# A change to a kernel

A Trainium2 kernel in raw Bass for eight cores. Each change is traced through the code before it is run; then its result is given, and at the end why.

## The inputs

From the reference program:

~~~python
D_MODEL = 2048
BATCH = 4
SEQ = 2048
DEPTH = 1
GRID_W = 64
CTX_LEN = 256
HEAD_DIM = 128
N_Q_HEADS = 12
N_KV_HEADS = 4
Q_PER_KV = N_Q_HEADS // N_KV_HEADS
N_FOURIER_GROUPS = 4
FOURIER_GROUP_DIM = 128
ATTN_WIDTH = N_Q_HEADS * HEAD_DIM
KV_WIDTH = N_KV_HEADS * HEAD_DIM
FOURIER_WIDTH = N_FOURIER_GROUPS * FOURIER_GROUP_DIM
IN_WIDTH = ATTN_WIDTH + 2 * KV_WIDTH + FOURIER_WIDTH
MIX_WIDTH = ATTN_WIDTH + FOURIER_WIDTH
D_FF = 4 * D_MODEL
Q_BLOCK = 128
ROPE_THETA = 10000.0
ROPE_AXIS_DIM = HEAD_DIM // 2
N_MOD = 6
EPS = 1e-6
kernel_name = "hybrid_gqa_fourier_dit_prefix_layer"
def setup_inputs(seed: int = 0) -> dict:
    key = jax.random.key(seed)
    ks = jax.random.split(key, 16)
    f32 = jnp.float32
    n = lambda k, shape, s: jax.random.normal(k, shape, f32) * s
    return {
        "x": n(ks[0], (BATCH, SEQ, D_MODEL), 1.0),
        "c": n(ks[1], (BATCH, D_MODEL), 1.0),
        "ctx": n(ks[2], (BATCH, CTX_LEN, D_MODEL), 1.0),
        "c_ctx": n(ks[3], (D_MODEL,), 1.0),
        "w_ada": n(ks[4], (DEPTH, D_MODEL, N_MOD * D_MODEL), D_MODEL ** -0.5),
        "b_ada": n(ks[5], (DEPTH, N_MOD * D_MODEL), 0.02),
        "norm1_g": 1.0 + n(ks[6], (DEPTH, D_MODEL), 0.02),
        "w_in": n(ks[7], (DEPTH, D_MODEL, IN_WIDTH), D_MODEL ** -0.5),
        "q_norm_g": 1.0 + n(ks[8], (DEPTH, HEAD_DIM), 0.02),
        "k_norm_g": 1.0 + n(ks[9], (DEPTH, HEAD_DIM), 0.02),
        "w_fourier": n(ks[10], (DEPTH, N_FOURIER_GROUPS, FOURIER_GROUP_DIM, FOURIER_GROUP_DIM), FOURIER_GROUP_DIM ** -0.5),
        "w_out": n(ks[11], (DEPTH, MIX_WIDTH, D_MODEL), MIX_WIDTH ** -0.5),
        "norm2_g": 1.0 + n(ks[12], (DEPTH, D_MODEL), 0.02),
        "w_mlp1": n(ks[13], (DEPTH, D_MODEL, D_FF), D_MODEL ** -0.5),
        "w_mlp2": n(ks[14], (DEPTH, D_FF, D_MODEL), D_FF ** -0.5),
        "final_norm_g": 1.0 + n(ks[15], (D_MODEL,), 0.02),
    }
~~~

## The kernel

This version passes the check below. Parts that the changes do not touch are left out, as marked.

~~~python
import numpy as np
from contextlib import ExitStack
import concourse.bass as bass
import concourse.mybir as mybir
from concourse.bass_utils import run_bass_kernel_spmd
F32 = mybir.dt.float32
BF16 = mybir.dt.bfloat16
ALU = mybir.AluOpType
AF = mybir.ActivationFunctionType
AX = mybir.AxisListType
D = 2048
SEQ = 2048
BATCH = 4
CTX = 256
NOWN = 1024
# ... lines 16 to 21 left out
KB = 1024
# ... lines 23 to 25 left out
NT = 18
# ... lines 27 to 30 left out
NQK = 42
QKU = [(t, 3) for t in range(NT)] + [(t, cb) for cb in range(3) for t in range(8)]
ADAORD = (2, 3, 5)
# ... lines 34 to 105 left out
def build_program():
    nc = bass.Bass("TRN2", target_bir_lowering=False)
    def din(name, shape, dt=F32):
        return nc.dram_tensor(name, list(shape), dt, kind="ExternalInput").ap()
# ... lines 110 to 117 left out
    g2col_d = din("g2col", [128, 16])
    w_in = din("w_in", [D, 3072])
    qkg_d = din("qkg", [128, 4, 128])
    wf_d = din("w_f", [4, 128, 128])
    w_out = din("w_out", [D, D])
    w1 = din("w1", [D, DFF])
    w2 = din("w2", [DFF, D])
    fg_d = din("fg_bc", [128, D])
    ident_d = din("ident", [128, 128])
    sel8_d = din("sel8", [128, 8])
    selr_d = din("selr", [128, 4, 128])
# ... lines 129 to 135 stand in the diff
    with ExitStack() as st:
        arena = st.enter_context(nc.sbuf_tensor("arena", [128, ARENA_BYTES // 4], F32))
        psum = st.enter_context(nc.psum_tensor("psum", [128, 4096], F32))
        def AV(off, nbytes, dt=F32):
            off, nbytes = int(off), int(nbytes)
            assert off % 4 == 0 and nbytes % 4 == 0 and off + nbytes <= ARENA_BYTES, (off, nbytes)
            a = arena[:, off // 4:(off + nbytes) // 4]
            if dt == BF16:
                a = a.bitcast(BF16)
            return a
        def PS(bank):
            return psum[:, bank * 512:(bank + 1) * 512]
        def PSB(bank):
            return psum[:, bank * 512:(bank + 1) * 512].bitcast(BF16)
        o = 0
        ident = AV(o, 256, BF16); o += 256
# ... lines 152 to 158 left out
        modcol = AV(o, 768).rearrange("p (m j r) -> p m j r", m=6, j=16); o += 768
        gs = AV(o, 192).rearrange("p (k j) -> p k j", k=3); o += 192
        stat = AV(o, 1408); o += 1408
        fcol = AV(o, 72); o += 72
        dcol = AV(o, 64); o += 64
        assert o <= 6.5 * KB
        base = 6.5 * KB
        WB = [AV(base, 16 * KB, BF16).rearrange("p (k n) -> p k n", k=16), AV(base + 16 * KB, 16 * KB, BF16).rearrange("p (k n) -> p k n", k=16)]
# ... lines 167 to 170 left out
        P0 = V0 + 18.5 * KB
        H0 = P0 + 16 * KB
        T0 = H0 + 72 * KB
# ... lines 174 to 176 left out
        PQ = AV(P0, 8 * KB, BF16).rearrange("p (v c n) -> p v c n", v=2, c=4)
        hT = AV(H0, 72 * KB, BF16).rearrange("p (t k n) -> p t k n", t=NT, k=16)
        XT = [AV(QT0 + i * 8 * KB, 8 * KB) for i in range(4)]
        XN = [AV(o_, 4 * KB, BF16) for o_ in (QT0 + 32 * KB, QT0 + 36 * KB, P0, P0 + 4 * KB)]
        JUNK1 = AV(T0 + 16 * KB, 4 * KB, BF16)
        MODROW1 = AV(QT0 + 40 * KB, 2 * KB)
        VT = [AV(QT0 + ((i + 4) % 8) * 4 * KB, 4 * KB, BF16).rearrange("p (k n) -> p k n", k=16) for i in range(8)]
# ... lines 184 to 197 stand in the diff
        SQ = AV(T0, 2 * KB)
        RA = [AV(T0 + 2 * KB + i * 2 * KB, 2 * KB) for i in range(2)]
        RB = [AV(T0 + 6 * KB + i * 2 * KB, 2 * KB) for i in range(2)]
        XB = [AV(T0 + 10 * KB + i * KB, KB, BF16) for i in range(3)]
        ROPE = [AV(T0 + 13 * KB + i * KB, KB).rearrange("p (a n) -> p a n", a=2) for i in range(7)]
        mixT = AV(H0, 32 * KB, BF16).rearrange("p (k n) -> p k n", k=16)
        FT = AV(H0 + 32 * KB, 16 * KB, BF16).rearrange("p (c a n) -> p c a n", c=4, a=2)
        PT = [AV(H0 + 48 * KB + i * 1536, 1536, BF16).rearrange("p (c n) -> p c n", c=2) for i in range(4)]
        ON = [AV(H0 + 54 * KB + i * 768, 768, BF16) for i in range(2)]
        ABT = [AV(H0 + 56 * KB + i * 2 * KB, 2 * KB, BF16).rearrange("p (a n) -> p a n", a=2) for i in range(2)]
        wcs = AV(H0 + 60 * KB, 2 * KB, BF16).rearrange("p (g d) -> p g d", g=8)
        cc_t = AV(H0 + 62 * KB, 512)
        sc_t = AV(H0 + 62 * KB + 512, 512)
# ... lines 211 to 217 stand in the diff
        WOF = AV(H0 + 32 * KB, 16 * KB, BF16).rearrange("p (k n) -> p k n", k=16)
        GT1 = AV(T0 + 4 * KB, 8 * KB)
        GT2 = AV(T0 + 12 * KB, 8 * KB)
        TMPE = [AV(E0 + i * 2 * KB, 2 * KB) for i in range(4)]
        JUNK2 = AV(T0, 4 * KB, BF16)
        XN2 = [AV(o_, 4 * KB, BF16) for o_ in (H0 + 48 * KB, H0 + 52 * KB, H0 + 60 * KB, E0 + 8 * KB)]
        h2T = mixT
        W2S0 = AV(H0 + 32 * KB, 16 * KB, BF16).rearrange("p (a n) -> p a n", a=4)
        W2S1 = AV(E0, 12 * KB, BF16).rearrange("p (a n) -> p a n", a=3)
        W2C = [[W2S0[:, j, :] for j in range(4)], [W2S1[:, j, :] for j in range(3)] + [AV(T0, 4 * KB, BF16)]]
        A2T = [AV(o_, 8 * KB, BF16).rearrange("p (j n) -> p j n", j=4) for o_ in (H0 + 64 * KB, T0 + 4 * KB)]
# ... lines 229 to 239 left out
        def sem(name):
            return st.enter_context(nc.semaphore(name))
        l_cc, l_cst, l_ident, l_qkg = sem('l_cc'), sem('l_cst'), sem('l_ident'), sem('l_qkg')
        l_xt = [sem('l_xt%d' % i) for i in range(4)]
        l_ada = [sem('l_ada%d' % i) for i in range(3)]
        l_adk = [sem('l_adk%d' % i) for i in range(3)]
        l_adb = [sem('l_adb%d' % i) for i in range(4)]
        l_wb = [sem('l_wb%d' % i) for i in range(2)]
        l_rope = [sem('l_rope%d' % i) for i in range(7)]
        l_ft, l_alt, l_four, l_selr, l_wof = sem('l_ft'), sem('l_alt'), sem('l_four'), sem('l_selr'), sem('l_wof')
        l_gt = [sem('l_gt%d' % i) for i in range(2)]
        l_acc = [sem('l_acc%d' % i) for i in range(8)]
        l_w2 = [sem('l_w2s%d' % i) for i in range(2)]
        l_fg, s_out = sem('l_fg'), sem('s_out')
        d_init, a_silu = sem('d_init'), sem('a_silu')
        a_xst, d_xn, p_xfl, d_xev = sem('a_xst'), sem('d_xn'), sem('p_xfl'), sem('d_xev')
# ... lines 256 to 262 stand in the diff
        p_adk, p_vp, d_vrow = sem('p_adk'), sem('p_vp'), sem('d_vrow')
        p_s, a_pt, p_pv, d_on = sem('p_s'), sem('a_pt'), sem('p_pv'), sem('d_on')
        p_b6, d_b6, p_b7, d_b7, p_adb = sem('p_b6'), sem('d_b6'), sem('p_b7'), sem('d_b7'), sem('p_adb')
        p_o, d_oacc = sem('p_o'), sem('d_oacc')
        a_n2, d_n2x, p_n2, d_n2e, a_n2e = sem('a_n2'), sem('d_n2x'), sem('p_n2'), sem('d_n2e'), sem('a_n2e')
# ... lines 268 to 293 stand in the diff
            for jb in range(4):
                ins = e.matmul(PS(bank)[32 * jb:32 * jb + 32, :], lhsT=STP[:, kc, :], rhs=slots[p % len(slots)][:, kc % 2, jb * 512:(jb + 1) * 512],
                               start=kc == 0, stop=kc == 15, skip_group_check=True)
            return ins
        def pe_select(e, bank, row):
            for q in range(4):
                ins = e.matmul(PS(bank)[:, q * 8:(q + 1) * 8], lhsT=row[:, q * 128:(q + 1) * 128], rhs=sel8, start=True, stop=True)
            return ins
        def pe_flip_x(e, t, b0):
            e.wait_ge(d_xn, t + 1)
            for half in range(2):
                if t == 2:
                    e.wait_ge(d_xev, half + 1)
                if t > 2:
                    e.wait_ge(d_xev, 2 * (t - 1) + half + 1)
                for k8 in range(8):
                    kc = half * 8 + k8
                    ins = e.transpose(out=PSB(b0 + half)[:, k8 * 128:(k8 + 1) * 128], in_=XN[t % 4][:, kc * 128:(kc + 1) * 128], identity=ident)
                ins.then_inc(p_xfl, 1)
        def pe_ada1(e, m, kc):
            if kc % 2 == 0:
                e.wait_ge(l_ada[(kc // 2) % 3], ada1_need(m, kc // 2))
            if kc == 0 and m == 0:
                e.wait_ge(d_modc, 1)
            ins = pe_modulation(e, m, kc, 7, ADA1, kc // 2)
            if kc % 2 or kc == 15:
                ins.then_inc(p_ada1, 1)
        def pe_tokens(e):
            e.wait_ge(a_silu, 1)
            for kc in range(14):
                pe_ada1(e, 1, kc)
            e.wait_ge(l_ident, 16)
            pe_flip_x(e, 0, 4)
            pe_flip_x(e, 1, 2)
            for kc in (14, 15):
                pe_ada1(e, 1, kc)
            e.wait_ge(d_mrow, 1)
            e.wait_ge(l_cst, 80)
# ... lines 332 to 339 stand in the diff
                if t >= 4:
                    e.wait_ge(a_vev, t - 3)
# ... lines 342 to 349 stand in the diff
                    kc += 2
        def pe_project_u(e, i, n):
            if n == 0:
                e.wait_ge(l_wb[1], 64)
# ... lines 354 to 356 left out
            elif n % 2 == 0:
                e.wait_ge(a_uf, UF_DONE[n // 2 - 2])
            else:
                e.wait_ge(d_pq, (3, 5)[n // 2 - 2])
            for k in range(16):
# ... lines 362 to 368 stand in the diff
                    pe_project_u(e, i, n)
                    if n in U_TICKS:
                        pe_ada1(e, 0, kc)
                        pe_ada1(e, 0, kc + 1)
                        kc += 2
        def pe_qk_flip(e, u, bank):
            if u in (16, 17):
                e.wait_ge(d_qctx, u - 15)
            else:
                e.wait_ge(g_xb, pool_adds(u))
            for h in range(4):
                ins = e.transpose(out=PSB(bank)[:, h * 128:(h + 1) * 128], in_=XB[u % 3][:, h * 128:(h + 1) * 128], identity=ident)
            return ins
        def pe_adk(e, tick):
            if tick < 16:
# ... lines 384 to 390 stand in the diff
            elif tick == 17:
                e.wait_ge(d_mrow, 3)
                pe_select(e, 7, MODROWK).then_inc(p_sel, 1)
        def pe_qk_unit(e, u, t, slot, ending):
            for k in range(16):
                ins = e.matmul(PS(bank_qk(u)), lhsT=hT[:, t, k, :], rhs=WB[slot][:, k, :], start=k == 0, stop=ending and k == 15)
            if ending:
# ... lines 398 to 463 stand in the diff
            if k == 1:
                e.wait_ge(a_ra, NQK)
                e.wait_ge(a_qev, NQK - 3)
# ... lines 467 to 470 left out
            for i in range(2):
                ch = pr * 2 + i
                ins = e.matmul(PS(b0 + i)[:, 0:GH * 128].rearrange("p (g n) -> p g n", g=GH), lhsT=kT[:, kh, ch * 128:(ch + 1) * 128],
# ... lines 474 to 489 left out
        def pe_ada2(e, what, m, a, t7):
            if what == 'mm':
# ... lines 492 to 494 left out
                if a % 2 == 0:
                    e.wait_ge(l_adb[i % 4], 16 * (i // 4 + 1))
# ... lines 497 to 506 left out
        def pe_fourier(e, what, x, g, c, t6):
# ... lines 508 to 522 left out
            elif what == 'x':
                e.wait_ge(l_alt, 16)
                e.matmul(PS(6), lhsT=EXT[:, g * 128:(g + 1) * 128], rhs=ALT[:, x * 512:(x + 1) * 512], start=False, stop=True).then_inc(p_b6, 1)
            else:
                if c == 0:
                    e.wait_ge(d_b6, t6)
                ab = ABT[(x * 4 + g) % 2]
                ins = e.matmul(PS(6), lhsT=wcs[:, 4 * c + g, :], rhs=ab[:, c, :], start=c == 0, stop=c == 1)
                if c == 1:
# ... lines 532 to 537 stand in the diff
                    pe_scores(e, k + 2)
                pe_values(e, k)
                for it, t6, t7 in PLAN[k]:
                    if it[0] == 'back':
                        if it[1] == NQK - 3:
                            e.wait_ge(a_qev, NQK - 3)
                        else:
                            e.wait_ge(d_b6, t6)
                        pe_qk_flip(e, it[1], 6).then_inc(p_b6, 1)
                    elif it[0] == 'vb':
                        e.wait_ge(d_vrow, 1)
# ... lines 549 to 551 left out
                        e.matmul(PS(7), lhsT=SELR[:, it[1], :], rhs=VROW, start=True, stop=True).then_inc(p_b7, 1)
# ... lines 553 to 562 left out
        def pe_n2flip(e, g, kps):
            for kp in kps:
                bank = 4 + kp % 4
# ... lines 566 to 596 left out
        def pe_mlp_up(e, b, j, tgs):
            if j == 0 and tgs[0] == 0:
                e.wait_ge(l_wb[b % 2], 16 * (6 + b // 2) + 48 * (b % 2))
# ... lines 600 to 615 left out
        def pe_mlp_down(e, idx, bs, t, cp):
            js = [(b, j) for b in bs for j in range(4)]
            b0 = 4 + (idx % 2) * 2
            for n, (b, j) in enumerate(js):
# ... lines 620 to 622 left out
                for ci in range(2):
                    cb = cp * 2 + ci
# ... lines 625 to 660 left out
        def act_v(e, t):
            e.wait_ge(p_v, t + 1)
            e.copy(out=V1[:, t, :, 0:128], in_=PS(t % 4).rearrange("p (h d) -> p h d", h=NKV)).then_inc(a_vev, 1)
        def act_tokens(e):
            e.wait_ge(l_cc, 16)
            e.wait_ge(d_init, 1)
# ... lines 667 to 676 left out
        def act_shift(e, kc):
            v = hT[:, 0:8, kc, :]
            e.activation(out=v, in_=v, func=AF.Identity, bias=modcol[:, 0, kc, 0:1], scale=1.0).then_inc(a_sh, 1)
        def act_fourier_input(e):
            for c in range(4):
# ... lines 682 to 686 left out
                if c >= 2:
                    e.wait_ge(d_pq, (3, 5)[c - 2])
                e.copy(out=UF[c % 2], in_=PS(bank_u(n))).then_inc(a_uf, 1)
                if c % 2 == 0:
                    e.mul(out=UF[2], in_=PS(bank_u(n)), mul=fcol[:, c * 4 + 2:c * 4 + 3]).then_inc(a_uf, 1)
        def act_qk_scale(e, u):
# ... lines 693 to 700 left out
            ins.then_inc(a_ra, 1)
        def act_qk(e):
            for u, (t, cb) in enumerate(QKU):
                c = st12(u)
                e.wait_ge(p_qk, u + 1)
                if u == 0:
                    e.wait_ge(d_modc, 2)
# ... lines 708 to 711 left out
                    act_qk_scale(e, u - 1)
                if u >= 3:
                    v = u - 3
# ... lines 715 to 736 stand in the diff
                src = psum[:, b0 * 512:(b0 + 2) * 512].rearrange("p (c n) -> p c n", c=2)[:, :, 0:GH * 128]
                e.activation(out=PT[k % 4], in_=src, func=AF.Exp, scale=SCALE).then_inc(a_pt, 1)
        def act_n2flip(e, g, kps):
            for kp in kps:
# ... lines 741 to 743 left out
                e.activation(out=h2T[:, kc, g * 512:(g + 1) * 512], in_=PSB(4 + kp % 4)[:, 512:1024], func=AF.Identity,
                             scale=gs[:, 2, kc:kc + 1], bias=modcol[:, 3, kc, 0:1]).then_inc(a_n2e, 1)
        def act_output(e):
            e.wait_ge(d_b7, N7)
            e.wait_ge(d_gs, 3)
# ... lines 749 to 794 left out
        def dve_norm_x(e, t):
# ... lines 796 to 799 left out
            e.tensor_scalar(out=XN[t % 4], in0=XT[t % 4], scalar1=col(c + 2), scalar2=None, op0=ALU.mult).then_inc(d_xn, 1)
        def dve_flip_x(e, t, b0):
            k = 1 if t >= 16 else 0
            for half in range(2):
                e.wait_ge(p_xfl, 2 * t + half + 1)
                e.tensor_tensor(out=hT[:, t, half * 8:(half + 1) * 8, :], in0=PSB(b0 + half).rearrange("p (k n) -> p k n", k=8),
                                in1=gs[:, k, half * 8:(half + 1) * 8].unsqueeze(2).to_broadcast([128, 8, 128]), op=ALU.mult).then_inc(d_xev, 1)
        def dve_columns(e, m, bank, done):
            e.tensor_tensor(out=modcol[:, m].rearrange("p (j q) r -> p q j r", q=4), in0=PS(bank)[:, 0:32].rearrange("p (q j r) -> p q j r", q=4, j=4),
                            in1=bcol[:, m].rearrange("p (j q) -> p q j", q=4).unsqueeze(3).to_broadcast([128, 4, 4, 2]), op=ALU.add).then_inc(done, 1)
        def dve_gs(e, k, m, r, gcol):
            e.scalar_tensor_tensor(out=gs[:, k, :], in0=modcol[:, m, :, r], scalar=1.0, in1=gcol, op0=ALU.add, op1=ALU.mult).then_inc(d_gs, 1)
        def dve_tokens(e):
            e.memset(STP, 0.0).then_inc(d_init, 1)
# ... lines 814 to 823 stand in the diff
            e.tensor_copy(out=MODROW1, in_=PS(7)).then_inc(d_mrow, 1)
            e.wait_ge(p_sel, 1)
            e.wait_ge(l_cst, 80)
            dve_columns(e, 1, 7, d_modc)
            e.wait_ge(d_modc, 1)
            dve_gs(e, 0, 1, 0, g1col)
            dve_gs(e, 1, 1, 1, g1col)
            e.wait_ge(d_gs, 2)
            dve_flip_x(e, 0, 4)
# ... lines 833 to 840 stand in the diff
            t = (i // 4) * 8 + i % 4
            e.scalar_tensor_tensor(out=VT[i], in0=hT[:, t + 4], scalar=fcol[:, 16:17],
                                   in1=hT[:, t], op0=ALU.mult, op1=ALU.add).then_inc(d_fold, 1)
        def dve_shift(e, kc):
            v = hT[:, 0:8, kc, :]
            e.tensor_scalar(out=v, in0=v, scalar1=modcol[:, 0, kc, 0:1], scalar2=None, op0=ALU.add).then_inc(d_sh, 1)
        def dve_fourier_input(e):
            e.wait_ge(d_xn, NT)
            e.wait_ge(d_xev, 2 * NT)
            dve_fold(e, 0)
            dve_fold(e, 2)
            for c, (n_, m_) in enumerate(FP):
# ... lines 853 to 855 left out
                bank = bank_u(2 * c + 1)
                e.wait_ge(p_u, 2 * c + 2)
                e.wait_ge(a_uf, UF_DONE[c])
                for v in range(2):
                    ucur = UF[2] if v == 1 and c % 2 == 0 else UF[c % 2]
                    e.scalar_tensor_tensor(out=PQ[:, v, c, :], in0=PS(bank), scalar=fcol[:, c * 4 + v:c * 4 + v + 1], in1=ucur,
                                           op0=ALU.mult, op1=ALU.add).then_inc(d_pq, 1)
                if c == 0:
                    e.tensor_copy(out=UFX, in_=PS(bank)[0:1, :]).then_inc(d_pq, 1)
        def dve_k_first(e):
            e.wait_ge(p_ada1, 14)
            e.memset(SHB, 0.0).then_inc(d_shb, 1)
            e.wait_ge(p_ada1, 16)
            e.tensor_copy(out=MODROW1, in_=PS(7)).then_inc(d_mrow, 1)
            e.wait_ge(p_sel, 2)
# ... lines 871 to 885 stand in the diff
            e.wait_ge(a_ra, u + 1)
            if t < 16:
                r = rope_no(u)
# ... lines 889 to 893 left out
                for f in range(2):
                    e.tensor_tensor(out=x5(rb)[:, :, :, f, :], in0=x5(ra)[:, :, :, 1 - f, :], in1=sin4[:, :, f, :].unsqueeze(1).to_broadcast([128, 4, 2, 32]),
                                    op=ALU.mult).then_inc(d_qrb, 1)
                e.wait_ge(d_qrb, 2 * r + 2)
                e.tensor_tensor(out=x3(ra), in0=x3(ra), in1=rope[:, 0, :].unsqueeze(1).to_broadcast([128, 4, 128]), op=ALU.mult).then_inc(d_qcos, 1)
            else:
                e.wait_ge(p_qfl, u - 2)
                e.wait_ge(l_qkg, 16)
# ... lines 902 to 923 stand in the diff
                        e.tensor_copy(out=MODROWK, in_=PS(7)).then_inc(d_mrow, 1)
                    if tick == 17:
                        e.wait_ge(p_sel, 3)
                        dve_columns(e, 4, 7, d_modc)
                    tick += 1
# ... lines 929 to 944 stand in the diff
                    if it[0] == 'back':
                        tv, cv = QKU[it[1]]
                        e.wait_ge(p_b6, t6 + 1)
                        e.tensor_copy(out=qT[:, cv * 4:(cv + 1) * 4, tv * 128:(tv + 1) * 128],
                                      in_=PSB(6)[:, 0:512].rearrange("p (h n) -> p h n", h=4)).then_inc(d_b6, 1)
                    elif it[0] == 'vb':
# ... lines 951 to 957 left out
                    elif it[0] == 'ada':
                        what, m, a = it[1:]
                        if what == 'row':
                            e.wait_ge(p_adb, 8 * (ADAORD.index(m) + 1))
# ... lines 962 to 965 left out
                        elif what == 'add':
# ... lines 967 to 969 left out
                            e.tensor_tensor(out=g, in0=PS(7), in1=g, op=ALU.add).then_inc(d_b7, 1)
# ... lines 971 to 981 left out
                    elif it[0] == 'flip':
                        qt, kh = divmod(it[1], NKV)
                        e.wait_ge(p_b6, t6 + 1)
                        e.tensor_copy(out=mixT[:, kh * GH:(kh + 1) * GH, qt * 128:(qt + 1) * 128],
                                      in_=PSB(6)[:, 0:GH * 128].rearrange("p (g n) -> p g n", g=GH)).then_inc(d_b6, 1)
# ... lines 987 to 999 left out
        def dve_n2flip(e, g, kps):
            for kp in kps:
                kc = kp * 2
                e.wait_ge(p_n2, 8 * g + kp + 1)
                e.tensor_scalar(out=h2T[:, kc, g * 512:(g + 1) * 512], in0=PSB(4 + kp % 4)[:, 0:512], scalar1=gs[:, 2, kc:kc + 1],
                                scalar2=modcol[:, 3, kc, 0:1], op0=ALU.mult, op1=ALU.add).then_inc(d_n2e, 1)
        def dve_n2x(e, t):
            e.wait_ge(a_n2, 3 * t + 3)
            e.tensor_scalar(out=XN2[t % 4], in0=ACC[t], scalar1=col(st3(50 + t) + 2), scalar2=None, op0=ALU.mult).then_inc(d_n2x, 1)
        def dve_output(e):
            e.wait_ge(d_b7, N7)
            for cb in range(4):
                ca = slice(cb * 512, (cb + 1) * 512)
                for t in range(8):
# ... lines 1014 to 1017 left out
                    e.tensor_tensor(out=TMPE[n % 4], in0=PS(n % 3), in1=GT1[:, ca], op=ALU.mult).then_inc(d_oacc, 1)
# ... lines 1019 to 1021 left out
                    e.tensor_tensor(out=ACC[t][:, ca], in0=ACC[t][:, ca], in1=TMPE[n % 4], op=ALU.add).then_inc(d_oacc, 1)
# ... lines 1023 to 1031 left out
        def dve_down(e, idx, t, cp):
            b0 = 4 + (idx % 2) * 2
            for ci in range(2):
                cb = cp * 2 + ci
# ... lines 1036 to 1041 left out
                e.tensor_tensor(out=ACC[t][:, ca], in0=PS(b0 + ci), in1=ACC[t][:, ca], op=ALU.add).then_inc(d_bacc, 1)
        def dve_finish(e, t):
# ... lines 1044 to 1047 left out
            for h in range(2):
                hs = slice(h * 1024, (h + 1) * 1024)
                e.scalar_tensor_tensor(out=ACC[t][:, hs], in0=ACC[t][:, hs], scalar=col(c + 2), in1=FGB[:, hs], op0=ALU.mult, op1=ALU.mult).then_inc(d_fin, 1)
        def dve_mlp(e):
# ... lines 1052 to 1055 left out
            for t in range(8):
# ... lines 1057 to 1060 left out
                e.tensor_tensor(out=col(c), in0=col(c2), in1=col(c2 + 1), op=ALU.add).then_inc(d_fst, 1)
# ... lines 1062 to 1064 left out
        def pool_w(e, s, src):
            e.dma_start(out=WB[s], in_=src.rearrange("(k p) n -> p k n", p=128)).then_inc(l_wb[s], 16)
        def pool_ada(e, m, p, slot, done):
            e.dma_start(out=slot, in_=w_ada[p * 256:p * 256 + 256, m * D:(m + 1) * D].rearrange("(a p) n -> p a n", p=128)).then_inc(done, 16)
        def pool_tokens(e):
            e.dma_start(out=ident, in_=ident_d[:, :]).then_inc(l_ident, 16)
# ... lines 1071 to 1075 left out
            for q in range(4):
                e.wait_ge(d_xn, WU_XN[q])
                e.dma_start(out=WB[1][:, q * 4:(q + 1) * 4, :], in_=w_in[q * 512:(q + 1) * 512, 5 * 512:6 * 512].rearrange("(k p) n -> p k n", p=128)).then_inc(l_wb[1], 16)
            for p in range(8):
# ... lines 1080 to 1082 left out
                if p == 6:
                    e.wait_ge(p_v, NT)
                    pool_w(e, 0, w_in[:, 3 * 512:4 * 512])
                pool_ada(e, 0, p, ADA1[p % 3], l_ada[p % 3])
        def pool_gains(e, u):
            if u < NQK and QKU[u][0] < 16:
# ... lines 1089 to 1092 left out
                e.tensor_tensor(out=ROPE[r % 7], in0=ROPE[r % 7], in1=qkg[:, gi:gi + 2, :], op=ALU.mult).then_inc(g_rope, 1)
        def pool_xb(e, u):
            if QKU[u][0] < 16:
                e.wait_ge(d_qcos, rope_no(u) + 1)
                if u >= 3:
                    e.wait_ge(p_qfl, u - 2)
                e.tensor_tensor(out=XB[u % 3], in0=RA[u % 2], in1=RB[u % 2], op=ALU.add).then_inc(g_xb, 1)
        def pool_qk(e):
            for p in range(3):
                e.wait_ge(p_u, (3, 7, 8)[p])
                pool_ada(e, 4, p, ADAK[p], l_adk[p])
            tick = 0
            for u, (t, cb) in enumerate(QKU):
                if u == 0:
                    pool_gains(e, 0)
                    pool_gains(e, 1)
                pool_gains(e, u + 2)
# ... lines 1110 to 1118 stand in the diff
                        pool_ada(e, 4, p + 3, ADAK[p % 3], l_adk[p % 3])
                    tick += 1
                if u == NT - 1:
                    e.wait_ge(p_qk, NT)
# ... lines 1123 to 1132 stand in the diff
                if t == 7 and cb == 1:
                    e.wait_ge(p_qk, NT + 16)
# ... lines 1135 to 1143 stand in the diff
                        i = ADAORD.index(it[2]) * 8 + it[3] // 2
                        if i + 4 < 24:
                            e.wait_ge(p_adb, i + 1)
                            pool_ada(e, ADAORD[(i + 4) // 8], (i + 4) % 8, ADA2[i % 4], l_adb[i % 4])
# ... lines 1148 to 1150 left out
        def pool_w2(e, b):
# ... lines 1152 to 1159 left out
            for j in range(4):
                e.tensor_tensor(out=W2C[b % 2][j], in0=W2C[b % 2][j], in1=GT2, op=ALU.mult).then_inc(g_w2, 1)
# ... lines 1162 to 1188 left out
        def sp_tokens(e):
# ... lines 1190 to 1194 left out
            e.dma_start(out=fcol, in_=fold_d[:, :]).then_inc(l_cst, 16)
# ... lines 1196 to 1201 left out
            e.wait_ge(l_wb[0], 16)
# ... lines 1203 to 1206 left out
        def sp_rope(e):
            e.wait_ge(p_ada1, 16)
            for u in range(NQK):
                t = QKU[u][0]
                if t < 16:
# ... lines 1212 to 1214 left out
                    if r == 22:
                        e.wait_ge(p_qk, NT)
# ... lines 1217 to 1244 left out
        with nc.Block() as block:
            @block.tensor
            def _(e):
# ... lines 1248 to 1254 left out
            def _(e):
# ... lines 1256 to 1262 left out
            def _(e):
# ... lines 1264 to 1270 left out
            def _(e):
# ... lines 1272 to 1276 left out
            def _(e):
# ... lines 1278 to 1292 left out
def _consts():
# ... lines 1294 to 1304 left out
    rope = np.stack([cos, sin], axis=1).astype(f)
    dft, orders, alts, folds = [], [], [], []
    for half in range(2):
        own, oth = _order(half)
        orders.append((own, oth))
        n = np.concatenate([own[:256], oth[:256]]).astype(np.int64)
        k = own.astype(np.int64)
        ang = 2.0 * np.pi * ((n[:, None] * k[None, :]) % SEQ).astype(np.float64) / SEQ
        tc, ts = np.cos(ang), np.sin(ang)
# ... lines 1314 to 1320 stand in the diff
            pb, qb, qa = np.full(128, sg), np.full(128, -sg), np.ones(128)
            if sp == c * 128:
                pb[0], qb[0], qa[0] = 0.0, 1.0, 0.0
            fold[:, c * 4:c * 4 + 4] = np.stack([pb, qb, qa, (1.0 + sg) * (1.0 + pb)], axis=1)
        fold[:, 16] = sg
        fold[:, 17] = 1.0 + sg
        folds.append(fold)
    c = np.arange(128, dtype=np.int64)
    angc = 2.0 * np.pi * ((c[:, None] * c[None, :]) % 128).astype(np.float64) / 128
    cc = (np.cos(angc) / 512.0).astype(f)
    sc = (-np.sin(angc) / 512.0).astype(f)
# ... lines 1332 to 1340 left out
def _in_maps(x, c, ctx, c_ctx, w_ada, b_ada, norm1_g, w_in, q_norm_g, k_norm_g, w_fourier,
             w_out, norm2_g, w_mlp1, w_mlp2, final_norm_g):
    K = _consts()
# ... lines 1344 to 1350 left out
    shared = dict(
# ... lines 1352 to 1357 left out
        ident=K['ident'], sel8=K['sel8'], selr=K['selr'], dft_cc=K['cc'], dft_sc=K['sc'],
# ... lines 1359 to 1384 left out
~~~

## The check

Each version is built for the chip and then run in the instruction-level simulator with its race detector on. The run must end, and the outputs must be finite and agree with the reference within bounds. A version can fail by a data race, a semaphore race, a deadlock, NaN or inf, wrong values, a read of memory that it has not written, or a refusal by the build. The simulator fills memory that was never written with NaN and refuses most reads of bytes that still belong to an earlier tile. The race detector takes semaphore waits and drains, with what follows from them, as order. Queue order serves between TensorE's matmuls and transposes, except in the row-tile case below; on another engine it does not order a compute instruction's write after an earlier compute instruction's read, whatever the distance. It also counts as data races, when nothing orders them, two engines on one PSUM bank and 32-partition quadrant, reads included; two matmuls from different row tiles of one tiling mode into one bank and quadrant; and two Pool instructions in which different Q7 cores both read or both write the same 16 partitions, the cores being counted from each operand's start partition. A wait on an engine's compute instruction covers its earlier compute instructions. Most reads of SBUF or PSUM bytes last written under another tensor's name are refused, padding included.

## Change 1, to the kernel above

~~~diff
--- before.py
+++ after.py
@@ -129,7 +129,7 @@
     rope_d = din("rope", [SEQ, 2, 128])
     dft_d = din("dft", [512, 2, NOWN])
     fold_d = din("fold", [128, 18])
-    alt_d = din("dft_alt", [1, NOWN])
+    alt_d = din("dft_alt", [3, NOWN])
     cc_d = din("dft_cc", [128, 128])
     sc_d = din("dft_sc", [128, 128])
     out_d = nc.dram_tensor("out", [NOWN, D], F32, kind="ExternalOutput").ap()
@@ -184,14 +184,14 @@
         UF = [AV(QT0 + 32 * KB + i * 2 * KB, 2 * KB) for i in range(3)]
         ADA1 = [AV(o_, 8 * KB, BF16).rearrange("p (a n) -> p a n", a=2) for o_ in (T0, T0 + 8 * KB, P0 + 8 * KB)]
         ADAK = [AV(QT0 + i * 8 * KB, 8 * KB, BF16).rearrange("p (a n) -> p a n", a=2) for i in (2, 0, 1)]
-        ADA2 = [AV(base + i * 8 * KB, 8 * KB, BF16).rearrange("p (a n) -> p a n", a=2) for i in range(4)]
+        ADA2 = [AV(base + i * 8 * KB, 8 * KB, BF16).rearrange("p (a n) -> p a n", a=2) for i in (2, 3, 0, 1)]
         SHB = AV(P0 + 8 * KB, 4 * KB, BF16).rearrange("p (k n) -> p k n", k=16)
         RV = AV(T0, 2 * KB)
         KHI = AV(QT0 + 32 * KB, KB, BF16)
         KROW = AV(P0 + 13 * KB, KB, BF16)
         ONE2 = AV(T0 + 20 * KB, 512, BF16).rearrange("p (a n) -> p a n", a=2)
         sgn = AV(T0 + 20 * KB + 512, 4)
-        EXT = AV(P0 + 12 * KB, KB, BF16)[0:1, :]
+        EXT = AV(P0 + 12 * KB, KB, BF16)[0:3, :]
         UFX = AV(QT0 + 38 * KB, 2 * KB)[0:1, :]
         MODROWK = AV(P0 + 14 * KB, 2 * KB)
         VROW = MODROWK
@@ -211,7 +211,7 @@
         wf_t = AV(H0 + 63 * KB, 2 * KB).rearrange("p (g d) -> p g d", g=4)
         MODROW2 = AV(H0 + 65 * KB, 2 * KB)
         SELR = AV(H0 + 67 * KB, 2 * KB).rearrange("p (j n) -> p j n", j=4)
-        ALT = AV(H0 + 69 * KB, 2 * KB, BF16)[0:1, :]
+        ALT = AV(H0 + 69 * KB, 2 * KB, BF16)[0:3, :]
         ACC = [AV(P0, 8 * KB), AV(P0 + 8 * KB, 8 * KB)] + [AV(QT0 + t * 8 * KB, 8 * KB) for t in range(6)]
         E0 = QT0 + 48 * KB
         assert E0 + 12 * KB <= P0
@@ -256,7 +256,7 @@
         p_ada1, d_mrow, p_sel, d_modc, d_gs = sem('p_ada1'), sem('d_mrow'), sem('p_sel'), sem('d_modc'), sem('d_gs')
         p_v, a_vev = sem('p_v'), sem('a_vev')
         d_fold, p_u, a_uf, d_pq = sem('d_fold'), sem('p_u'), sem('a_uf'), sem('d_pq')
-        d_shb, p_shk, d_krow, p_shp, d_ub = sem('d_shb'), sem('p_shk'), sem('d_krow'), sem('p_shp'), sem('d_ub')
+        d_shb, p_shk, d_krow = sem('d_shb'), sem('p_shk'), sem('d_krow')
         d_sh, a_sh = sem('d_sh'), sem('a_sh')
         p_qk, a_qst, d_qred, a_ra, d_qrb, d_qcos, d_qctx = (sem('p_qk'), sem('a_qst'), sem('d_qred'), sem('a_ra'), sem('d_qrb'), sem('d_qcos'), sem('d_qctx'))
         g_rope, g_xb, p_qfl, a_qev = sem('g_rope'), sem('g_xb'), sem('p_qfl'), sem('a_qev')
@@ -268,26 +268,36 @@
         p_a, a_a2, p_b, d_bacc, g_w2 = sem('p_a'), sem('a_a2'), sem('p_b'), sem('d_bacc'), sem('g_w2')
         a_fs, d_fst, d_fin = sem('a_fs'), sem('d_fst'), sem('d_fin')
         PLAN, N6, N7 = attention_plan()
-        SHIFT_TICKS = (15, 16, 17)
-        U_TICKS = (1, 2, 4)
+        SHIFT_TICKS = (16, 17)
+        U_TICKS = (1, 3, 5, 7)
+        NOPEN = 6
         WU_XN = (6, 9, 12, 14)
         FP = ((0, 2), (1, 3), (4, 6), (5, 7))
         UF_DONE = (2, 3, 5, 6)
-        ACT_KC = (1, 3, 5, 7, 9, 11)
-        DVE_KC = (0, 2, 4, 6, 8, 10, 12, 13, 14, 15)
-        K4_TICKS = [0] * 6 + [2 if t % 3 == 0 else 1 for t in range(6, NT)]
+        ACT_KC = (1, 3, 5, 7, 9, 11, 13, 15)
+        DVE_KC = (0, 2, 4, 6, 8, 10, 12, 14)
+        LATE_FLIPS = {13: (7, 8), 14: (9,), 15: (10, 11), 16: (12,), 17: (13, 14)}
+        K4_TICKS = [0] * 6 + [2 if t in (6, 12) else 1 for t in range(6, NT)]
         def ada1_need(m, p):
             return 16 * ((0 if m == 1 else (3, 3, 2)[p % 3]) + p // 3 + 1)
         def bank_u(n):
             return (18 + n) % 4
         def bank_qk(u):
-            return (26 + u) % 4
+            return (2 + u) % 4 if u < 4 else u if u < NOPEN else u % 4
+        def bank_s(k):
+            return 2 - 2 * (k % 2)
+        def bank_flip(v):
+            return 6 if v == 0 else 4 + (v + 1) % 3
         def a_item(b, j, tg):
             return 8 * b + (4 * tg + j if b == 0 else 2 * j + tg)
         def b7_full(m, a):
             return {2: 3 + a, 3: 7, 5: 8 + a}[m]
         def norm_ahead(t):
-            return (t + 3,) if t < 6 else (9, 10) if t == 6 else (t + 4,) if t + 4 < NT else ()
+            return ((3,), (), (4,), (5,), (6, 7), (8, 9))[t] if t < 6 else (t + 4,) if t + 4 < NT else ()
+        def flip_ahead(t):
+            return ((2,), (), (3,), (4,), (5,), (6, 7))[t] if t < 6 else (t + 2,) if t + 2 < NT else ()
+        def flips_behind(u):
+            return (u - 6,) if u < 13 else LATE_FLIPS[u] if u < 18 else (u - 3,)
         def xt_done(t):
             return 16 * (t // 4 + 1)
         def pe_modulation(e, m, kc, bank, slots, p):
@@ -332,8 +342,8 @@
             pe_select(e, 7, MODROW1).then_inc(p_sel, 1)
             kc = 0
             for t in range(NT):
-                if 0 < t < NT - 2:
-                    pe_flip_x(e, t + 2, 4)
+                for n in flip_ahead(t):
+                    pe_flip_x(e, n, 4)
                 e.wait_ge(d_xev, 2 * t + 2)
                 if t == 0:
                     e.wait_ge(l_wb[0], 16)
@@ -342,8 +352,6 @@
                 for k in range(16):
                     ins = e.matmul(PS(t % 4), lhsT=hT[:, t, k, :], rhs=WB[0][:, k, :], start=k == 0, stop=k == 15)
                 ins.then_inc(p_v, 1)
-                if t == 0:
-                    pe_flip_x(e, 2, 4)
                 if t in SHIFT_TICKS:
                     pe_ada1(e, 0, kc)
                     pe_ada1(e, 0, kc + 1)
@@ -362,7 +370,7 @@
                 ins = e.matmul(PS(bank_u(n)), lhsT=VT[i][:, k, :], rhs=WB[1][:, k, :], start=k == 0, stop=k == 15)
             ins.then_inc(p_u, 1)
         def pe_fourier_input(e):
-            kc = 6
+            kc = 4
             for c, pair in enumerate(FP):
                 for a, i in enumerate(pair):
                     n = 2 * c + a
@@ -384,7 +392,7 @@
                 if tick % 2 == 0:
                     e.wait_ge(l_adk[(tick // 2) % 3], 16 * (tick // 6 + 1))
                 if tick == 0:
-                    e.wait_ge(d_ub, 5)
+                    e.wait_ge(d_modc, 2)
                 ins = pe_modulation(e, 4, tick, 7, ADAK, tick // 2)
                 if tick % 2:
                     ins.then_inc(p_adk, 1)
@@ -398,66 +406,78 @@
                 ins.then_inc(p_qk, 1)
         def pe_k_row(e, u, t):
             e.matmul(PS(bank_qk(u)), lhsT=ONE2[:, 1 if t >= 16 else 0, :], rhs=KROW, start=False, stop=True).then_inc(p_qk, 1)
-        def pe_shift_row(e, bank, slot, done):
+        def pe_shift_rows(e):
             for k in range(16):
-                ins = e.matmul(PS(bank), lhsT=SHB[:, k, :], rhs=WB[slot][:, k, :], start=k == 0, stop=k == 15)
-            ins.then_inc(done, 1)
+                e.matmul(PS(6)[0:64, :], lhsT=SHB[:, k, 0:64], rhs=WB[1][:, k, :], start=k == 0, stop=k == 15, skip_group_check=True)
+                ins = e.matmul(PS(6)[64:128, :], lhsT=SHB[:, k, 64:128], rhs=WB[0][:, k, :], start=k == 0, stop=k == 15, skip_group_check=True)
+            ins.then_inc(p_shk, 1)
+        def pe_value_row(e):
+            e.wait_ge(d_shb, 5)
+            e.wait_ge(l_wb[0], 64)
+            e.wait_ge(d_modc, 3)
+            for k in range(16):
+                ins = e.matmul(PS(7), lhsT=SHB[:, k, :], rhs=WB[0][:, k, :], start=k == 0, stop=k == 15)
+            ins.then_inc(p_vp, 1)
         def pe_k_first(e):
             e.wait_ge(l_wb[0], 32)
-            e.wait_ge(a_uf, 5)
-            pe_qk_unit(e, 0, 0, 0, False)
-            e.wait_ge(d_pq, 7)
-            pe_qk_unit(e, 1, 1, 0, False)
-            pe_ada1(e, 0, 12)
-            pe_ada1(e, 0, 13)
-            e.wait_ge(a_uf, 6)
-            pe_qk_unit(e, 2, 2, 0, False)
-            pe_ada1(e, 0, 14)
-            pe_ada1(e, 0, 15)
-            e.wait_ge(d_pq, 9)
-            pe_qk_unit(e, 3, 3, 0, False)
+            for u in range(NOPEN):
+                if u == 0:
+                    e.wait_ge(a_uf, 5)
+                elif u == 1:
+                    e.wait_ge(d_pq, 7)
+                elif u == 2:
+                    e.wait_ge(a_uf, 6)
+                elif u == 3:
+                    e.wait_ge(d_pq, 9)
+                pe_qk_unit(e, u, u, 0, False)
+                if u == 2:
+                    pe_ada1(e, 0, 12)
+                    pe_ada1(e, 0, 13)
+                if u == 4:
+                    pe_ada1(e, 0, 14)
+                    pe_ada1(e, 0, 15)
             e.wait_ge(d_mrow, 2)
             pe_select(e, 7, MODROW1).then_inc(p_sel, 1)
-            e.wait_ge(d_shb, 3)
-            pe_shift_row(e, 6, 0, p_shk)
+            e.wait_ge(d_shb, 4)
+            pe_shift_rows(e)
+            pe_adk(e, 0)
+            pe_adk(e, 1)
             e.wait_ge(d_krow, 2)
-            for u in range(4):
+            for u in range(NOPEN):
                 pe_k_row(e, u, u)
-            e.wait_ge(d_shb, 4)
-            e.wait_ge(d_modc, 2)
-            pe_shift_row(e, 7, 1, p_shp)
         def pe_qk(e):
             pe_k_first(e)
-            tick = 0
+            tick = 2
             for u, (t, cb) in enumerate(QKU):
-                if u < 4:
+                if u < NOPEN:
                     continue
                 slot = (0, 1, 0, 1)[0 if cb == 3 else cb + 1]
                 if cb < 3 and t == 0:
                     e.wait_ge(l_wb[slot], (80, 48, 96)[cb])
                 if u == NT:
-                    e.wait_ge(d_sh, 10)
-                    e.wait_ge(a_sh, 6)
-                e.wait_ge(a_ra, u - 3)
+                    e.wait_ge(d_sh, 8)
+                    e.wait_ge(a_sh, 8)
+                e.wait_ge(a_ra, u - 5 if u < 10 else u - 3)
                 pe_qk_unit(e, u, t, slot, cb < 3)
                 if cb == 3:
                     pe_k_row(e, u, t)
-                for v in (u - 4,) if u < 6 else (2, 3) if u == 6 else (u - 3,):
-                    if v >= 3:
+                for v in flips_behind(u):
+                    if v == 0:
+                        e.wait_ge(d_krow, 4)
+                    if v == 1:
+                        e.wait_ge(a_qev, 1)
+                    if v == 2 or v == 3:
+                        e.wait_ge(a_ra, v + 3)
+                    if v >= 4:
                         e.wait_ge(a_qev, v - 2)
-                    pe_qk_flip(e, v, 4 + v % 3).then_inc(p_qfl, 1)
+                    pe_qk_flip(e, v, bank_flip(v)).then_inc(p_qfl, 1)
                 for _ in range(K4_TICKS[t] if cb == 3 else 1 if cb == 0 and t >= 1 else 0):
                     pe_adk(e, tick)
                     tick += 1
-                if cb == 2 and t == 6:
-                    e.wait_ge(d_shb, 8)
-                    e.wait_ge(l_wb[0], 64)
-                    e.wait_ge(d_modc, 3)
-                    pe_shift_row(e, 7, 0, p_vp)
         def pe_scores(e, k):
             ui, pr = divmod(k, NPAIR)
             qt, kh = divmod(ui, NKV)
-            b0 = (k % 2) * 2
+            b0 = bank_s(k)
             if k == 0:
                 e.wait_ge(a_ra, NQK - 2)
                 e.wait_ge(a_qev, NT + 1)
@@ -532,6 +552,7 @@
                     ins.then_inc(p_b6, 1)
         def pe_attention(e):
             pe_scores(e, 0)
+            pe_value_row(e)
             pe_scores(e, 1)
             for k in range(NSTEP):
                 if k + 2 < NSTEP:
@@ -715,22 +736,23 @@
                     tv, cv = QKU[v]
                     e.wait_ge(p_qfl, v + 1)
                     if v == 0:
-                        e.wait_ge(d_ub, 5)
+                        e.wait_ge(d_krow, 4)
                         e.wait_ge(p_u, 8)
                     if v == NT:
                         e.wait_ge(p_adk, 8)
                     dst = kT[:, :, tv * 128:(tv + 1) * 128] if cv == 3 else qT[:, cv * 4:(cv + 1) * 4, tv * 128:(tv + 1) * 128]
-                    e.copy(out=dst, in_=PSB(4 + v % 3)[:, 0:512].rearrange("p (h n) -> p h n", h=4)).then_inc(a_qev, 1)
+                    e.copy(out=dst, in_=PSB(bank_flip(v))[:, 0:512].rearrange("p (h n) -> p h n", h=4)).then_inc(a_qev, 1)
                 e.wait_ge(d_qred, u + 1)
                 e.activation(out=stat[:, c + 4:c + 8], in_=stat[:, c:c + 4], func=AF.Ln, scale=1.0 / HD, bias=EPS).then_inc(a_qst, 1)
                 e.wait_ge(a_qst, 3 * u + 2)
                 e.activation(out=stat[:, c + 8:c + 12], in_=stat[:, c + 4:c + 8], func=AF.Exp, scale=-0.5).then_inc(a_qst, 1)
-                if 8 <= u < 14:
-                    act_shift(e, ACT_KC[u - 8])
+                if 5 <= u < 13:
+                    e.wait_ge(p_qk, 8)
+                    act_shift(e, ACT_KC[u - 5])
             act_qk_scale(e, NQK - 1)
         def act_attention(e):
             for k in range(NSTEP):
-                b0 = (k % 2) * 2
+                b0 = bank_s(k)
                 e.wait_ge(p_s, k + 1)
                 if k >= 4:
                     e.wait_ge(p_pv, k - 3)
@@ -814,10 +836,12 @@
             e.memset(V1[:, :, :, 128:129], 1.0).then_inc(d_init, 1)
             e.memset(ONE2, 0.0).then_inc(d_init, 1)
             e.wait_ge(d_init, 3)
-            e.memset(ONE2[0:2, 0, :], 1.0).then_inc(d_init, 1)
-            e.memset(ONE2[32:34, 1, :], 1.0).then_inc(d_init, 1)
+            e.memset(ONE2[64:66, 0, :], 1.0).then_inc(d_init, 1)
+            e.memset(ONE2[96:98, 1, :], 1.0).then_inc(d_init, 1)
             e.wait_ge(l_ident, 16)
-            e.scalar_tensor_tensor(out=sgn, in0=ident[:, 1:2], scalar=-1.0, in1=ident[:, 33:34], op0=ALU.mult, op1=ALU.subtract).then_inc(d_init, 1)
+            e.scalar_tensor_tensor(out=sgn, in0=ident[:, 2:3], scalar=-1.0, in1=ident[:, 65:66], op0=ALU.mult, op1=ALU.subtract).then_inc(d_init, 1)
+            e.wait_ge(d_init, 6)
+            e.tensor_tensor(out=sgn, in0=sgn, in1=ident[:, 97:98], op=ALU.subtract).then_inc(d_init, 1)
             dve_norm_x(e, 0)
             dve_norm_x(e, 1)
             e.wait_ge(p_ada1, 8)
@@ -833,8 +857,8 @@
             dve_flip_x(e, 1, 2)
             dve_norm_x(e, 2)
             for t in range(NT):
-                if t + 2 < NT:
-                    dve_flip_x(e, t + 2, 4)
+                for n in flip_ahead(t):
+                    dve_flip_x(e, n, 4)
                 for n in norm_ahead(t):
                     dve_norm_x(e, n)
         def dve_fold(e, i):
@@ -871,15 +895,18 @@
             dve_columns(e, 0, 7, d_modc)
             e.wait_ge(d_modc, 2)
             e.wait_ge(d_shb, 1)
-            e.tensor_copy(out=SHB[:, :, 0:2], in_=modcol[:, 0, :, 0:1].to_broadcast([128, 16, 2])).then_inc(d_shb, 1)
-            e.tensor_copy(out=SHB[:, :, 32:34], in_=modcol[:, 0, :, 1:2].to_broadcast([128, 16, 2])).then_inc(d_shb, 1)
+            e.tensor_copy(out=SHB[:, :, 0:3], in_=modcol[:, 0, :, 0:1].to_broadcast([128, 16, 3])).then_inc(d_shb, 1)
+            e.tensor_copy(out=SHB[:, :, 64:66], in_=modcol[:, 0, :, 0:1].to_broadcast([128, 16, 2])).then_inc(d_shb, 1)
+            e.tensor_copy(out=SHB[:, :, 96:98], in_=modcol[:, 0, :, 1:2].to_broadcast([128, 16, 2])).then_inc(d_shb, 1)
             e.wait_ge(p_shk, 1)
             e.wait_ge(d_pq, 9)
             e.tensor_copy(out=KHI, in_=PS(6)).then_inc(d_krow, 1)
             e.wait_ge(d_krow, 1)
-            e.wait_ge(d_init, 6)
+            e.wait_ge(d_init, 7)
             e.scalar_tensor_tensor(out=KROW, in0=KHI, scalar=sgn, in1=PS(6), op0=ALU.mult, op1=ALU.add).then_inc(d_krow, 1)
-            e.tensor_copy(out=SHB, in_=modcol[:, 0, :, 0:1].to_broadcast([128, 16, 128])).then_inc(d_shb, 1)
+            e.scalar_tensor_tensor(out=EXT, in0=KHI[0:3, :], scalar=sgn[0:3, :], in1=PS(6)[0:3, :], op0=ALU.mult, op1=ALU.add).then_inc(d_krow, 1)
+            e.wait_ge(d_krow, 3)
+            e.tensor_copy(out=EXT[0:1, :], in_=UFX).then_inc(d_krow, 1)
         def dve_qk_two(e, u):
             t, cb = QKU[u]
             ra, rb, xb = RA[u % 2], RB[u % 2], XB[u % 3]
@@ -902,22 +929,16 @@
                 e.tensor_tensor(out=x3(xb), in0=x3(ra), in1=qkg[:, 2, :].unsqueeze(1).to_broadcast([128, 4, 128]), op=ALU.mult).then_inc(d_qctx, 1)
         def dve_qk(e):
             dve_k_first(e)
-            tick = 0
+            tick = 2
             for u, (t, cb) in enumerate(QKU):
                 c = st12(u)
                 e.wait_ge(a_qst, 3 * u + 1)
                 e.tensor_reduce(out=stat[:, c:c + 4], in_=x3(SQ), axis=AX.X, op=ALU.add).then_inc(d_qred, 1)
                 if u >= 1:
                     dve_qk_two(e, u - 1)
-                if 8 <= u < 18:
-                    dve_shift(e, DVE_KC[u - 8])
-                if u == 2:
-                    e.wait_ge(p_shp, 1)
-                    e.wait_ge(d_pq, 9)
-                    for c in range(4):
-                        e.scalar_tensor_tensor(out=PQ[:, 0, c, :], in0=PS(7), scalar=fcol[:, c * 4 + 3:c * 4 + 4], in1=PQ[:, 0, c, :],
-                                               op0=ALU.mult, op1=ALU.add).then_inc(d_ub, 1)
-                    e.scalar_tensor_tensor(out=EXT, in0=PS(7)[0:1, :], scalar=fcol[0:1, 17:18], in1=UFX, op0=ALU.mult, op1=ALU.add).then_inc(d_ub, 1)
+                if 5 <= u < 13:
+                    e.wait_ge(p_qk, 8)
+                    dve_shift(e, DVE_KC[u - 5])
                 for _ in range(K4_TICKS[t] if cb == 3 else 1 if cb == 0 and t >= 1 else 0):
                     if tick == 16:
                         e.wait_ge(p_adk, 8)
@@ -929,16 +950,12 @@
                 if cb == 0 and t == 5:
                     e.wait_ge(d_modc, 3)
                     dve_gs(e, 2, 4, 0, g2col)
-                    e.tensor_tensor(out=dcol, in0=modcol[:, 0, :, 1], in1=modcol[:, 0, :, 0], op=ALU.subtract).then_inc(d_shb, 1)
-                    e.wait_ge(p_shp, 1)
-                    e.memset(SHB, 0.0).then_inc(d_shb, 1)
-                    e.wait_ge(d_shb, 6)
-                    e.tensor_copy(out=SHB[:, :, 0:1], in_=modcol[:, 0, :, 0:1]).then_inc(d_shb, 1)
+                    e.tensor_tensor(out=dcol, in0=modcol[:, 0, :, 1], in1=modcol[:, 0, :, 0], op=ALU.subtract).then_inc(d_gs, 1)
+                    e.wait_ge(d_gs, 4)
                     e.tensor_copy(out=SHB[:, :, 32:33], in_=dcol.unsqueeze(2)).then_inc(d_shb, 1)
-                if cb == 2 and t == 6:
-                    e.wait_ge(p_vp, 1)
-                    e.tensor_copy(out=VROW, in_=PS(7)).then_inc(d_vrow, 1)
             dve_qk_two(e, NQK - 1)
+            e.wait_ge(p_vp, 1)
+            e.tensor_copy(out=VROW, in_=PS(7)).then_inc(d_vrow, 1)
         def dve_attention(e):
             for k in range(NSTEP):
                 for it, t6, t7 in PLAN[k]:
@@ -1110,9 +1127,9 @@
                 if u >= 1:
                     pool_xb(e, u - 1)
                 if u == 1:
-                    e.wait_ge(p_shp, 1)
+                    e.wait_ge(p_shk, 1)
                     pool_w(e, 1, w_in[:, 0:512])
-                for _ in range(K4_TICKS[t] if cb == 3 else 0):
+                for _ in range(2 if u == 1 else K4_TICKS[t] if cb == 3 else 0):
                     p = tick // 2
                     if tick % 2 and p + 3 < 8:
                         e.wait_ge(p_adk, p + 1)
@@ -1123,10 +1140,6 @@
                     pool_w(e, 0, w_in[:, 512:1024])
                     e.dma_start(out=FT, in_=dft_d.rearrange("(c p) a n -> p c a n", p=128)).then_inc(l_ft, 16)
                     e.dma_start(out=ALT, in_=alt_d[:, :]).then_inc(l_alt, 16)
-                if cb == 2 and t == 6:
-                    e.wait_ge(p_vp, 1)
-                    pool_ada(e, ADAORD[0], 0, ADA2[0], l_adb[0])
-                    pool_ada(e, ADAORD[0], 1, ADA2[1], l_adb[1])
                 if t == 7 and cb == 0:
                     e.wait_ge(p_qk, NT + 8)
                     pool_w(e, 1, w_in[:, 1024:1536])
@@ -1135,9 +1148,12 @@
                     pool_w(e, 0, w_in[:, 4 * 512:5 * 512])
             pool_xb(e, NQK - 1)
         def pool_attention(e):
-            e.wait_ge(p_qk, NQK)
-            pool_ada(e, ADAORD[0], 2, ADA2[2], l_adb[2])
-            pool_ada(e, ADAORD[0], 3, ADA2[3], l_adb[3])
+            for p in range(4):
+                if p == 0:
+                    e.wait_ge(p_qk, NQK)
+                if p == 2:
+                    e.wait_ge(p_vp, 1)
+                pool_ada(e, ADAORD[0], p, ADA2[p], l_adb[p])
             for k in range(NSTEP):
                 for it, t6, t7 in PLAN[k]:
                     if it[0] == 'ada' and it[1] == 'mm' and it[3] % 2:
@@ -1314,7 +1330,8 @@
         sp = np.where(n == 0)[0][0]
         ts[sp] = np.where(k % 2 == 0, 0.0, np.where(k % 4 == 1, 1.0, -1.0))
         dft.append(np.stack([tc, ts], axis=1).astype(f))
-        alts.append(np.where(k % 2 == 1, 0.0, np.where(k % 4 == 0, 1.0, -1.0)).astype(f).reshape(1, NOWN))
+        mean = np.where(k == 0, float(SEQ), 0.0)
+        alts.append(np.stack([np.where(k % 2 == 1, 0.0, np.where(k % 4 == 0, 1.0, -1.0)), mean, mean]).astype(f))
         sg = 1.0 if half == 0 else -1.0
         fold = np.zeros((128, 18), f)
         for c in range(4):
~~~

### Trace

1. Hunks in order.
- alt_d becomes [3, NOWN]; EXT and ALT become three partitions.
- The ADA2 slots permute to (2,3,0,1).
- p_shp and d_ub go.
- SHIFT_TICKS, U_TICKS, NOPEN, ACT_KC, DVE_KC, K4_TICKS, bank_qk, bank_s, bank_flip and the norm/flip schedules change.
- The PE token loop uses flip_ahead; the u phase starts at kc 4.
- pe_shift_rows fills bank 6 from both WB slots; pe_value_row moves into attention on bank 7.
- Six K units stay open instead of four; flips lag.
- ACT evictions use bank_flip; shifts start at u=5.
- DVE: ONE2/sgn rows 64-65 and 96-97, SHB columns, EXT by DVE, PQ correction removed, VROW copy after the QK loop.
- Pool: tick start, WB[1] wait, ADA2 loads. Host: alts has three rows.

2. Token phase. flip_ahead gives t=0:2, 1:none, 2:3, 3:4, 4:5, 5:6 and 7, then t+2. Does a unit ever lack its tile? Unit 3 needs tile 3, flipped at t=2; unit 7 needs tile 7, flipped at t=5. norm_ahead makes 3 at t=0, 4 at 2, 5 at 3, 6 and 7 at 4, 8 and 9 at 5, each in DVE order before its flip. Tile 2 waits `d_xev, half + 1` for banks 4 and 5; tile 7 waits 13 and 14, which is tile 6. XN[9%4] needs flip 5, issued at t=4. PE runs no further ahead than the old t+2. ACT's token lines are left out, but demand on them falls no earlier than before.

3. Modulation m=0: t=16,17 do kc 0-3; U_TICKS do 4-11; pe_k_first does 12-15. All sixteen occur. Pool's p=6 load waits `p_v, NT`, and tokens use only p=0,1, so no cycle forms.

4. Open units. bank_qk(0..5) = 2,3,0,1,4,5. Units 0-3 wait a_uf 5, d_pq 7, a_uf 6, d_pq 9, matching bank_u(4..7) = 2,3,0,1. Banks 4 and 5 last held flip 17, read by `d_xev` 36, awaited at t=17. Units 6-9 go to 2,3,0,1 and wait a_ra 1-4, the old occupants. Unit 10 (bank 2) waits a_ra 7, which is unit 6. No bank is overwritten early.

5. pe_shift_rows. Outputs [0:64] and [64:128] share bank 6. Does one start wipe the other? The Trainium skill's PSUM page says that first_mm clears bits only in the quadrants written, so the interleaved groups are independent. Both contract all 128 rows, so only the column tile differs. WB[1] still holds u weights: Pool reloads it after `e.wait_ge(p_shk, 1)`. WB[0] holds K.

6. Row arithmetic. SHB columns 0:3 and 64:66 hold the latent shift, 96:98 the context shift, the rest zero. sgn is -1 at 2, 65 and 97. KROW row 64 is the bf16 high part, row 65 the remainder, likewise 96/97; ONE2 picks 64:66 or 96:98. d_init: memsets 1-3, ONE2 rows 4 and 5, sgn 6, then the in-place subtract after wait 6 gives 7; KROW waits 7. All rows of bank 6 are written, so no NaN enters KROW.

7. EXT: rows 0-2 come from KHI, sgn and PS(6); after `d_krow` 3 row 0 becomes UFX. Row 1 is high, row 2 low. UFX is ready by d_pq 9. Is dropping the PQ correction right? A constant over SEQ tokens has a cosine sum of 2048 at k=0 and zero elsewhere, and a zero sine sum; `mean` is exactly that, with 2048 exact in bf16. The `x` matmul adds it where the n=512 cosine term was added. alts rows stack to (3,1024), matching alt_d and ALT. The scale 1/512 already sits in cc.

8. Bank 6 afterwards. Flip 0 goes there after `d_krow, 4`, the EXT copy, later than every DVE read of PS(6). Flip 1 also uses 6, after a_qev 1. Flips 2 and 3 use banks 4 and 5, waiting a_ra 5 and 6, the open units 4 and 5. Flip 4 (bank 6) waits a_qev 2. In general v reuses v-3's bank and waits v-2. ACT reads the same bank_flip. KHI can be covered by kT only after d_krow 4.

9. Does the flip lag deadlock?
- ACT u=3 wants flip 0, issued at PE u=6, which needs a_ra 1; ACT already has 3.
- ACT u=5 wants flip 2 at PE u=8, which needs a_ra 5; scale(4) precedes the eviction.
- ACT u=6 wants flip 3, which needs a_ra 6; scale(5) comes first.
- PE 13 waits a_ra 10 (ACT u=10 before evicting 7), then flips 7 and 8; flip 8's a_qev 6 dates from ACT u=8 and its XB needs only flip 5.
- PE 15: flip 11 needs XB 11, needing a_ra 12 and p_qfl 9 (flip 8).
- PE 17: flip 14 needs a_ra 15, ACT u=15 before evicting 12, and p_qfl 12.
- PE 18: flip 15 needs a_qev 13, evicted at ACT u=15.
The lag is then the ordinary u-3.

10. Shifts. ACT and DVE alter hT[0:8] from u=5 after `p_qk, 8`, the eighth K unit. On DVE at u=5, PE unit 7 needs a_ra 2 and flip 0. KC lists cover 0-15 once. PE u=18 waits 8 and 8.

11. ADAK ticks: 2 in pe_k_first plus 14 in K4_TICKS make 16; DVE starts at 2, Pool runs 2 at u=1. Pool's first wait, p_adk 1, is met by PE ticks 0,1 before the k rows. Tick 8 at PE 11 needs p=4, loaded at Pool u=6 after p_adk 2 (PE u=6). Tick 0's `d_modc, 2` protects bank 7.

12. Value row. d_shb: memset 1, copies 2-4, column 32 gives 5; dcol takes d_gs to 4. The column-32 write follows DVE's p_shk wait. VROW now also has live rows 1, 2, 64, 65, 96 and 97. SELR's contents are left out, but it also picks gate rows from modulation blocks of 32 that carry a context column, so it should select row 32j alone. l_wb[0] 64 is the V reload. Bank 7 is free at d_modc 3.

13. Attention start. Last QK units 38-41 use 2,3,0,1. Scores 0 uses 2,3 after a_ra 40; scores 1 uses 0,1 after a_ra 42. Flips 36-38 sit in 5,6,4 and are evicted by a_qev 39 before scores 1. PE sends p_vp without needing Pool's ADA2; DVE copies VROW, and `vb` waits d_vrow.

14. ADA2 p=0,1 land in WB[1] after p_qk 42; p=2,3 land in WB[0] after p_vp. Later WB reloads are in left-out lines; whether they count on which slots finish last cannot be seen. This is the largest open point.

15. Weighing: no printed line gives a fault. The riskiest new access is flip 0 into bank 6, which DVE has just read; `e.wait_ge(d_krow, 4)` closes it. The forecast is a pass, with the slot permutation against unseen reloads as the remaining doubt.

Verdict before the run: it passes the check (chance of passing: 83 in 100).

### Result

The version passed the check. It also gave the right result on a Trainium2 chip.

## Why change 1 passed

A near version deadlocked:

~~~text
DeadlockException: Deadlock detected!
simulate(): machine quiescent with 5 timeline(s) still parked — deadlock:
  Core 0: ACT waits for PE, PE waits for ACT.
  Core 0: ACT is stuck at I-11426 (EventSemaphore, just before kernel.py:742): p_qfl (Sem177) is 1 and must be >= 2. PE I-1215 (Matmult, kernel.py:388) would add 1, but comes 5 instructions after I-1210, where PE is stuck; 37 more instructions would add to it.
  Core 0: PE is stuck at I-1210 (EventSemaphore, just before kernel.py:388): a_ra (Sem171) is 4 and must be >= 5. ACT I-11440 (Activation, kernel.py:719) would add 1, but comes 14 instructions after I-11426, where ACT is stuck; 37 more instructions would add to it.
[cut]
~~~

From that version to this one:

~~~diff
--- before.py
+++ after.py
@@ -288,5 +288,5 @@
             return 2 - 2 * (k % 2)
         def bank_flip(v):
-            return 4 + (v + 2) % 3
+            return 6 if v == 0 else 4 + (v + 1) % 3
         def a_item(b, j, tg):
             return 8 * b + (4 * tg + j if b == 0 else 2 * j + tg)
@@ -465,7 +465,9 @@
                     if v == 0:
                         e.wait_ge(d_krow, 4)
-                    if v == 1 or v == 2:
-                        e.wait_ge(a_ra, v + 4)
-                    if v >= 3:
+                    if v == 1:
+                        e.wait_ge(a_qev, 1)
+                    if v == 2 or v == 3:
+                        e.wait_ge(a_ra, v + 3)
+                    if v >= 4:
                         e.wait_ge(a_qev, v - 2)
                     pe_qk_flip(e, v, bank_flip(v)).then_inc(p_qfl, 1)
~~~

The delicate place is the lagged flips against two open K units in banks 4 and 5. `act_qk` at u scales u-1 (one `a_ra`) and then waits `p_qfl, v + 1` for v = u-3. A flip v that waits for more than v+3 on `a_ra` therefore waits for something ACT does only after that flip.

Here `bank_flip` puts flips 0 and 1 in bank 6, so flip 1 needs only `e.wait_ge(a_qev, 1)`, met at ACT u=3. Flips 2 and 3 enter banks 4 and 5 under `e.wait_ge(a_ra, v + 3)`: 5 and 6, issued by ACT at u=5 and u=6 just before it evicts those flips.

The near version put flip 1 in bank 4, still holding open unit 4, and waited `v + 4`, which is 5. At u=4 ACT had made `a_ra` 4 and wanted `p_qfl` 2. The message shows exactly that: `a_ra` 4 of 5 at I-1210, `p_qfl` 1 of 2 at I-11426. Its flip 2, waiting for 6 while ACT at u=5 has 5, would have closed the same circle (not run).

The rule is the order of increments and waits in the code.

The trace in hindsight. The forecast was right. One sentence is false: step 2 says that the demand on ACT's token lines falls no earlier than before, but `norm_ahead` now asks for tile 9 at t=5, before flip 8, where the old one asked for it at t=6, after flip 8. The run ended, so this earlier demand did no harm. Steps 8 and 9 decide it: step 8 names every bank and bank wait of flips 0 to 4, and step 9 tests ACT u=3, 5 and 6 with correct counts. Step 9 skips ACT u=4 with flip 1, where the near version stopped. That case closes: flip 1 waits `a_qev, 1`, which ACT gives at u=3.

Step 15 names flip 0 behind `e.wait_ge(d_krow, 4)` as riskiest; that line is not among those that differ from the near version.

Step 12 (what SELR picks) and step 14 (later reloads of the WB slots) rested on left-out lines, as did step 2 on ACT's token lines. The passing run and the right result on the chip settle these doubts.

To carry over. When a change lags PE flips and lets them reuse banks of open units, compare, for every early flip, the count it waits for with what the evicting engine has issued before it waits for that same flip.
